# A change to a kernel

A Trainium2 kernel in Tile. Each change is traced through the code before it is run; then its result is given, and at the end why.

## The inputs

From the reference program:

~~~python
D_MODEL = 1024
BATCH = 1
SEQ = 256
DEPTH = 2
GRID_W = 64
CTX_LEN = 256
CHUNK = 128
GM_WIDTH = D_MODEL
GM_GROUPS = 8
GM_GROUP_DIM = GM_WIDTH // GM_GROUPS
DA_HEADS = 8
DA_HEAD_DIM = 64
DA_V_DIM = 2 * DA_HEAD_DIM
DA_QK_WIDTH = DA_HEADS * 2 * DA_HEAD_DIM
DA_V_WIDTH = DA_HEADS * DA_V_DIM
ATTN_BLOCK = 128
ROPE_BASE = 10000.0
RW_HEAD = 64
RW_WIDTH = D_MODEL
RW_HEADS = RW_WIDTH // RW_HEAD
DECAY_LORA = 64
AAA_LORA = 64
GATE_LORA = 160
N_BRANCH = 3
D_FF = ((8 * D_MODEL + 3 * 256 - 1) // (3 * 256)) * 256
RMS_EPS = 1e-6
GN_EPS = 64e-5
GM_COLS = 2 * GM_WIDTH
DA_COLS = 2 * DA_QK_WIDTH + DA_V_WIDTH
RW_COLS = 3 * RW_WIDTH + 2 * DECAY_LORA + 2 * AAA_LORA + GATE_LORA
GATE_COLS = N_BRANCH * D_MODEL
P_TOTAL = GM_COLS + DA_COLS + RW_COLS + GATE_COLS
P_SPLITS = [GM_COLS, GM_COLS + DA_COLS, GM_COLS + DA_COLS + RW_COLS]
kernel_name = 'hybrid_gmlp_diffattn_rwkv7_dit_block'
~~~

The reference program's inputs, by name, type and shape:

~~~text
x: float32 [1, 256, 1024]
c: float32 [1, 1024]
ctx: float32 [1, 256, 1024]
c_ctx: float32 [1024]
ada_w: float32 [2, 1024, 6144]
ada_b: float32 [2, 6144]
norm1_g: float32 [2, 1024]
norm2_g: float32 [2, 1024]
w_in: float32 [2, 1024, 11680]
gm_v_g: float32 [2, 1024]
gm_ws: float32 [2, 8, 128, 128]
gm_bs: float32 [2, 8, 128]
da_q_g: float32 [2, 64]
da_k_g: float32 [2, 64]
da_lambda: float32 [2, 4, 64]
da_subln_g: float32 [2, 128]
rw_mu: float32 [2, 3488]
rw_w0: float32 [2, 2, 1024]
rw_w2: float32 [2, 2, 64, 1024]
rw_a0: float32 [2, 2, 1024]
rw_a2: float32 [2, 2, 64, 1024]
rw_g2: float32 [2, 160, 1024]
rw_kk: float32 [2, 1024]
rw_ka: float32 [2, 1024]
rw_rk: float32 [2, 16, 64]
rw_ln_w: float32 [2, 1024]
rw_ln_b: float32 [2, 1024]
w_br_a: float32 [2, 1024, 1024]
w_br_b: float32 [2, 1024, 1024]
w_br_c: float32 [2, 1024, 1024]
w_o: float32 [2, 1024, 1024]
ffn_wi: float32 [2, 1024, 5632]
ffn_wo: float32 [2, 2816, 1024]
~~~

## The kernel

This version passes the check below. Parts that the changes do not touch are left out, as marked.

~~~python
import math
from contextlib import ExitStack
import numpy as np
import concourse.bass as bass
import concourse.tile as tile
from concourse import mybir
from concourse._compat import with_exitstack
F32 = mybir.dt.float32
F32R = mybir.dt.float32r
AF = mybir.ActivationFunctionType
ALU = mybir.AluOpType
AX = mybir.AxisListType
PSUM = bass.MemoryType.PSUM
DRAM = bass.MemoryType.DRAM
DEPTH = 2
D = 1024
KT = 8
DFF = 2816
FT = 22
CH = 32
NCH = 8
RMS_EPS = 1e-6
GN_EPS = 64e-5
# ... lines 24 to 27 left out
NV = 171
C_ID, C_BO, C_MG, C_MN, C_ML, C_RS = 0, 128, 256, 384, 448, 480
NC_ = 744
def pair_cols(p):
    return [RW0 + 128 * p, RW0 + 1024 + 128 * p, RW0 + 2048 + 128 * p]
# ... lines 33 to 106 left out
def pack_lora(i):
    res = np.zeros((DEPTH, 8, 128, 512), np.float32)
    for l in range(DEPTH):
        for p in range(8):
            s = slice(p * 128, p * 128 + 128)
            res[l, p, :, 0:128] = i["rw_w2"][l][:, :, s].reshape(128, 128)
            res[l, p, :, 128:256] = i["rw_a2"][l][:, :, s].reshape(128, 128)
            res[l, p, :, 256:384] = i["rw_g2"][l][:128, s]
            res[l, p, :32, 384:512] = i["rw_g2"][l][128:, s]
    return res
# ... lines 117 to 122 left out
    slot, s = rr // 32, rr % 32
# ... lines 124 to 136 left out
def rope_tables():
    n = 256
    row = (np.arange(n) // 64).astype(np.float32)
    colp = (np.arange(n) % 64).astype(np.float32)
    inv = (np.float32(10000.0) ** (-np.arange(0, 32, 2, dtype=np.float32) / np.float32(32))).astype(np.float32)
    ang = np.concatenate([row[:, None] * inv, colp[:, None] * inv], -1).astype(np.float32)
    ang = np.concatenate([ang, ang], -1)
    cos, sin = np.cos(ang).T.astype(np.float32), np.sin(ang).T.astype(np.float32)
    sg = np.where(np.arange(64) < 32, -1.0, 1.0).astype(np.float32)[:, None]
    sin = sin * sg
    return np.ascontiguousarray(np.concatenate([np.concatenate([cos, cos], 0), np.concatenate([sin, sin], 0)], 1))
def rev(ap):
    return ap[:, ::-1]
def v8(ap):
    return ap.rearrange("p (j i) -> p j i", i=32)
class Kern:
    def __init__(self, ctx, tc, a, npg=67, dbg=None, stop=None):
        self.tc, self.nc, self.a = tc, tc.nc, a
        self.dbg = dbg or {}
        self.stop = stop
        self.sb = ctx.enter_context(tc.tile_pool(name="sb", bufs=1))
        self.ps = ctx.enter_context(tc.tile_pool(name="ps", bufs=1, space=PSUM))
        self.dr = ctx.enter_context(tc.tile_pool(name="dr", bufs=1, space=DRAM))
        self.npg = npg
        self.n = 0
        self.nhp = 16
        self.wi_ = 0
        self.plan = [u for l in range(DEPTH) for u in plan(l)]
        self.raw, self.hl = {}, {}
        self.dma_i, self.spl_i = 0, 0
        self.use = 0
    def nm(self, s):
        self.n += 1
        return f"{s}_{self.n}"
    def pg(self, s, dt=F32, shape=(128, 512)):
        return self.sb.tile(list(shape), dt, tag="pg", name=self.nm(s), bufs=self.npg)
    def hp(self, s, w=256):
        return self.sb.tile([128, w], F32, tag="hp", name=self.nm(s), bufs=self.nhp)
    def ct(self, s, shape, dt=F32):
        return self.sb.tile(list(shape), dt, tag=s, name=s)
    def sm(self, s, w=8):
        return self.sb.tile([128, w], F32, tag="sm", name=self.nm(s), bufs=24)
    def bank(self, tag, bufs, s, shape=(128, 512)):
        return self.ps.tile(list(shape), F32, tag=tag, name=self.nm(s), bufs=bufs)
    def mm_(self, s="mm"):
        return self.bank("mm", 2, s)
    def rs_(self, s="rs", shape=(128, 512)):
        return self.bank("rs", 2, s, shape)
    def at_(self, s="at", shape=(128, 512)):
        return self.bank("at", 2, s, shape)
    def act(self, out, in_, f=AF.Identity, bias=0.0, scale=1.0, **k):
        return self.nc.scalar.activation(out=out, in_=in_, func=f, bias=bias, scale=scale, **k)
    def tt(self, out, a, b, op=ALU.mult):
        return self.nc.vector.tensor_tensor(out, a, b, op=op)
    def ts(self, out, a, s1, s2=None, op0=ALU.mult, op1=None, eng=None):
        e = eng or self.nc.vector
        if s2 is None:
            return e.tensor_scalar(out, a, s1, None, op0=op0)
        return e.tensor_scalar(out, a, s1, s2, op0=op0, op1=op1)
    def stt(self, out, a, s, b, op0=ALU.mult, op1=ALU.mult):
        return self.nc.vector.scalar_tensor_tensor(out=out, in0=a, scalar=s, in1=b, op0=op0, op1=op1)
    def mm(self, out, lhsT, rhs, start=True, stop=True):
        return self.nc.tensor.matmul(out, lhsT, rhs, start=start, stop=stop)
    def dump(self, name, ap):
        if name in self.dbg:
            self.nc.sync.dma_start(out=self.dbg[name], in_=ap)
    def _dma(self, upto):
        while self.dma_i <= min(upto, len(self.plan) - 1):
            i = self.dma_i
            t = self.sb.tile([128, 1024], F32, tag="wr", name=self.nm("wr"), bufs=2)
            self.nc.sync.dma_start(out=t, in_=self.a["W"][i])
            self.raw[i] = t
            self.dma_i += 1
    def _split(self, upto):
        while self.spl_i <= min(upto, len(self.plan) - 1):
            i = self.spl_i
            self._dma(i + 1)
            if self.plan[i][0] != "ada":
                r = self.raw.pop(i)
                hi = self.sb.tile([128, 1024], F32R, tag="wh", name=self.nm("wh"), bufs=2)
                lo = self.sb.tile([128, 1024], F32R, tag="wl", name=self.nm("wl"), bufs=2)
                self.act(hi, r)
                e = self.nc.gpsimd if i % 3 == 2 else self.nc.vector
                e.tensor_tensor(lo, r, hi.bitcast(F32), op=ALU.subtract)
                self.hl[i] = (hi, lo)
            self.spl_i += 1
    def wget(self, *key):
        i = self.wi_
        assert self.plan[i] == key, (self.plan[i], key)
        self.wi_ += 1
        self._dma(i + 1)
        self._split(i + 1)
        if key[0] == "ada":
            return self.raw.pop(i)
        return self.hl.pop(i)
    def split(self, src, nm, n0=0, n1=512, eng=None):
        hi, lo = self.pg(nm + "h", F32R), self.pg(nm + "l", F32R)
        self.act(hi[:, n0:n1], src)
        (eng or self.nc.vector).tensor_tensor(lo[:, n0:n1], src, hi[:, n0:n1].bitcast(F32), op=ALU.subtract)
        return hi, lo
    def fm(self, key, rhs, n0, n1, box):
        hi, lo = self.wget(*key)
        ps = self.mm_()
        for k in range(8):
            h, w = hi[:, k * 128:k * 128 + 128], lo[:, k * 128:k * 128 + 128]
            xh, xl = rhs[k][0][:, n0:n1], rhs[k][1][:, n0:n1]
            self.mm(ps[:, n0:n1], h, xh, k == 0, False)
            self.mm(ps[:, n0:n1], h, xl, False, False)
            self.mm(ps[:, n0:n1], w, xh, False, k == 7)
            if k == 3:
                yield 1.3 * (n1 - n0) * 5
        box.append(ps)
    def tm(self, key, rhs, nch, box):
        banks = [self.mm_() for _ in range(nch // 2)]
        for h in range(2):
            hi, lo = self.wget(*key, h)
            for c in range(nch):
                o = banks[c // 2][:, (c % 2) * 256:(c % 2) * 256 + 256]
                for k in range(4):
                    xh, xl = (t[:, c * 128:c * 128 + 128] for t in rhs[h * 4 + k])
                    wh, wl = hi[:, k * 256:k * 256 + 256], lo[:, k * 256:k * 256 + 256]
                    st = h == 0 and k == 0 and c % 2 == 0
                    self.nc.tensor.matmul(o, xh, wh, start=st, stop=False, skip_group_check=True)
                    self.nc.tensor.matmul(o, xh, wl, start=False, stop=False, skip_group_check=True)
                    self.nc.tensor.matmul(o, xl, wh, start=False, stop=h == 1 and k == 3, skip_group_check=True)
                yield 1300
        box.append(banks)
    def rsqrt(self, out, v, w, tag):
        y0, y2 = self.hp(tag + "y0", w) if w <= 256 else self.pg(tag + "y0"), self.hp(tag + "y2", w) if w <= 256 else self.pg(tag + "y2")
        y0, y2 = y0[:, :w], y2[:, :w]
        self.act(y0, v, AF.Abs_reciprocal_sqrt)
        self.act(y2, y0, AF.Square)
        self.stt(y2, y2, -0.5, v)
        self.stt(out, y2, 1.5, y0, ALU.add, ALU.mult)
    def norm(self, l, which, x, n, h_out):
        A, B = self.nA[which], self.nB[which]
        ps = self.rs_("nrm")
# ... lines 274 to 281 left out
        for k in range(8):
            xr = self.pg("xr")
            self.tt(xr[:, :n], x[k][:, :n], r[:, :n])
            for s in range(n // 256):
                c = slice(s * 256, s * 256 + 256)
                self.ts(xr[:, c], xr[:, c], A[:, s, k:k + 1], B[:, s, k:k + 1], ALU.mult, ALU.add)
            h_out.append(self.split(xr[:, :n], "h", 0, n))
            yield 0
    def ada_round(self, l, r):
        nc = self.nc
        ps = self.at_("ada")
        for k in range(8):
            u = [self.wget("ada", l, r, k, g) for g in range(2)]
            for g in range(4):
                self.mm(ps[32 * g:32 * g + 32, :], self.sil[:, k, :], u[g // 2][:, (g % 2) * 512:(g % 2) * 512 + 512], k == 0, k == 7)
            yield 800
        t = self.pg("adat")
        self.act(t, ps)
        yield 0
        pt = self.at_("adaT", (128, 4, 128))
        for cc in range(4):
            nc.tensor.transpose(pt[:, cc, :], t[:, cc * 128:cc * 128 + 128], self.ident)
        yield 400
        for v in range(2):
            o = self.mod[l][:, v, r * 16:r * 16 + 16].rearrange("p (g c) -> p g c", c=4)
            i = pt.rearrange("p c (g m) -> p g c m", m=32)[:, :, :, v]
            b = self.vec[l][:, V_ADAB + r * 16:V_ADAB + r * 16 + 16].rearrange("p (g c) -> p g c", c=4)
            self.tt(o, i, b, ALU.add)
        if r == 0:
            self.coef(l, 0, 8, 0, V_N1)
        if r == 1:
            for v in range(2):
                self.ts(self.gh[l][:, 0, v, :], self.mod[l][:, v, 16:24], 0.5)
        if r == 2:
            self.coef(l, 1, 32, 24, V_N2)
            for v in range(2):
                self.ts(self.gh[l][:, 1, v, :], self.mod[l][:, v, 40:48], 0.5)
        yield 0
    def coef(self, l, which, sc, sh, vg):
        for v in range(2):
            self.stt(self.cA[l][:, which, v, :], self.mod[l][:, v, sc:sc + 8], 1.0, self.vec[l][:, vg:vg + 8], ALU.add, ALU.mult)
            self.nc.vector.tensor_copy(self.cB[l][:, which, v, :], self.mod[l][:, v, sh:sh + 8])
    def setup(self):
# ... lines 325 to 365 left out
        self.xsT = [self.dr.tile([16, 128, 32], F32, name=f"xsT{i}", tag=f"xsT{i}") for i in range(2)]
        self.xs = [self.dr.tile([16, 128, 32], F32, name=f"xs{i}", tag=f"xs{i}") for i in range(2)]
        self.ns = [self.dr.tile([16, 128, 32], F32, name=f"ns{i}", tag=f"ns{i}") for i in range(2)]
        for t in self.xsT + self.xs:
            nc.sync.dma_start(out=t.rearrange("j p t -> p j t"), in_=z.rearrange("p (j t) -> p j t", t=32))
        d = lambda n, s: self.dr.tile(s, F32, name=n, tag=n)
        self.d_u, self.d_gv = d("d_u", [8, 128, 512]), d("d_gv", [4, 128, 1024])
        self.d_q, self.d_k, self.d_v = d("d_q", [8, 128, 512]), d("d_k", [8, 128, 512]), d("d_v", [4, 128, 1024])
        self.d_g, self.d_c = d("d_g", [24, 128, 512]), d("d_c", [8, 128, 512])
        self.d_x = d("d_x", [8, 128, 512])
# ... lines 376 to 378 left out
    def shift(self, ps, l, m, n, z):
        d = self.der[l]
        self.act(z[:, :n], ps[:, :n], scale=d[:, m:m + 1])
        pd = self.pad[self.padi % 2]
        self.padi += 1
        g = n // 256
        self.act(pd[:, :g, 1:257], ps[:, :n].rearrange("p (g i) -> p g i", i=256), scale=d[:, 28 + m:29 + m])
        z3 = z[:, :n].rearrange("p (g i) -> p g i", i=256)
        self.tt(z3, z3, pd[:, :g, 0:256], ALU.add)
        self.tt(z3, z3, pd[:, :g, 2:258], ALU.add)
# ... lines 389 to 391 left out
        for i, nm in enumerate(("w", "a", "g", "g2")):
# ... lines 393 to 425 left out
        ps = self.rs_("gg")
# ... lines 427 to 437 left out
        yield 1300
    def pair_colsg(self, l, h, p):
        for i, c in enumerate(pair_cols(p)):
            n = 512 if i or l < DEPTH - 1 else 256
            box = []
            yield from self.fm(("win", l, c), h, 0, n, box)
            t = self.pg("z" + "rkv"[i])
            self.shift(box[0], l, i * 8 + p, n, t)
            self.nc.sync.dma_start(out=self.d_z[p, i][:, :n], in_=t[:, :n])
            yield 2600
        self.z.add(p)
    def prep(self, l, g, seg, out):
        nc = self.nc
# ... lines 451 to 455 left out
        st = {"T": {}, "KBT": {}, "l": l, "g": g, "seg": seg, "full": full}
        while not all(p in self.z and p in self.zp for p in pairs):
            yield "wait"
        zs, kks = [], []
        for p in pairs:
            zt = [self.hp("z" + "rkv"[i]) if i or full else None for i in range(3)]
            for i in range(3):
                if zt[i] is not None:
                    nc.sync.dma_start(out=zt[i], in_=self.d_z[p, i][:, sl])
            zs.append(zt)
        raw, sq, ps = self.pg("kraw"), self.pg("ksq"), self.rs_("kss")
# ... lines 467 to 485 left out
        for q, p in enumerate(pairs):
# ... lines 487 to 503 left out
            for d in range(2):
# ... lines 505 to 509 left out
                cs, E, Ei = (self.sb.tile([128, 264], F32, tag="ep", name=self.nm("ep"), bufs=6) for _ in range(3))
# ... lines 511 to 515 left out
                nc.gpsimd.tensor_copy(st["Pt"][:, (d * 2 + q) * 8:(d * 2 + q) * 8 + 8], E3[:, :, 32])
# ... lines 517 to 521 left out
                KB = self.pg("KB", shape=(128, 8, 2, 32))
                self.tt(KB[:, :, sK, :], v8(kd), Ei3[:, :, 1:33])
                self.stt(KB[:, :, sB, :], v8(kb), 0.5, Ei3[:, :, 1:33])
                T = [self.pg("T", shape=(128, 2, 4, 64)) for _ in range(2)]
# ... lines 526 to 535 left out
                for j in range(8):
                    self.mm(ps[64:128, j, :w], KB[0:64, j, :, :].rearrange("p s i -> p (s i)"), T[j // 4][0:64, 0, j % 4, :w])
                    self.mm(ps[0:64, j, :w], KB[64:128, j, :, :].rearrange("p s i -> p (s i)"), T[j // 4][64:128, 1, j % 4, :w])
                yield 1
                mg = self.cst[:, C_MG + 64 * d:C_MG + 64 * d + w]
                for hf in range(2):
                    js = slice(4 * hf, 4 * hf + 4)
                    self.tt(T[hf][64:128, 0, :, :w], ps[64:128, js, :w], mg[64:128].unsqueeze(1).to_broadcast([64, 4, w]))
                    self.tt(T[hf][0:64, 1, :, :w], ps[0:64, js, :w], mg[0:64].unsqueeze(1).to_broadcast([64, 4, w]))
                N = self.hp("N")
                mn = self.cst[:, C_MN + 32 * d:C_MN + 32 * d + 32]
                self.tt(v8(N), ps[:, :, 0:32], mn.unsqueeze(1).to_broadcast([128, 8, 32]))
                for h in range(2):
                    uq = 3 - (h * 2 + d)
                    nc.sync.dma_start(out=self.ns[q][0:8, 32 * uq:32 * uq + 32, :].rearrange("j p t -> p j t"), in_=v8(N)[32 * uq:32 * uq + 32])
                st["Nt"][q, d] = N
                st["T"][q, d] = T
                pk = self.rs_("pk", (128, 4, 128))
                kbf = KB.rearrange("p j s i -> p (j s i)")
                for m in range(4):
                    nc.tensor.transpose(pk[:, m, :], kbf[:, m * 128:m * 128 + 128], self.ident)
                yield 1
                kt = self.pg("KBT", shape=(128, 4, 2, 64))
                self.act(kt[64:128, :, 1, :], pk[64:128, :, 0:64])
                self.act(kt[64:128, :, 0, :], pk[0:64, :, 0:64])
# ... lines 561 to 564 left out
            if full:
# ... lines 566 to 568 left out
                self.stt(t2, zr, v_[:, V_RK + p:V_RK + p + 1], s)
                ps = self.rs_("bs")
                self.mm(ps[:, 0:256], self.bones, t2)
                yield 1
                self.tt(st["bon"][:, q * 256:q * 256 + 256], ps[:, 0:256], zv)
        L = self.sb.tile([128, 16, 16], F32, tag="L", name=self.nm("L"), bufs=1)
# ... lines 575 to 580 left out
        W = self.lw
        for s in range(14, -1, -1):
            n = 15 - s
            tmp = self.sb.tile([128, 16, 16], F32, tag="ltmp", name=self.nm("ltmp"), bufs=1)
            self.tt(tmp[:, :n, :n], W[:, s + 1:, s + 1:].rearrange("p t c -> p c t"), L[:, s, s + 1:].unsqueeze(1).to_broadcast([128, n, n]))
            nc.vector.tensor_reduce(out=W[:, s, s + 1:], in_=tmp[:, :n, :n], op=ALU.add, axis=AX.X)
            if s % 5 == 0:
                yield 1
        Wt = self.sb.tile([128, 16, 16], F32, tag="Wt", name=self.nm("Wt"), bufs=1)
        self.nc.vector.tensor_copy(Wt, W.rearrange("p a b -> p b a"))
        for src, dst in ((W, self.xsT), (Wt, self.xs)):
            for q in range(2):
                for b in range(2):
                    o = dst[q][0:8].rearrange("j (u r) t -> (j u) r t", r=32)
                    nc.sync.dma_start(out=o[:, 16 * b:16 * b + 16, 16 * b:16 * b + 16], in_=src[q * 64 + b * 32:q * 64 + b * 32 + 32])
        X16T, X16 = self.pg("X16T", shape=(128, 2, 8, 32)), self.pg("X16", shape=(128, 2, 8, 32))
        for q in range(2):
            nc.sync.dma_start(out=X16T[:, q], in_=self.xsT[q][0:8].rearrange("j p t -> p j t"))
            nc.sync.dma_start(out=X16[:, q], in_=self.xs[q][0:8].rearrange("j p t -> p j t"))
        for _ in range(3):
            yield 1
        ps = self.rs_("lv", (128, 2, 8, 32))
        for q in range(2):
            for j in range(8):
                for uq in range(4):
                    r = slice(32 * uq, 32 * uq + 32)
                    d = (3 - uq) % 2
                    self.mm(ps[r, q, j, :], v8(st["Nt"][q, d])[r, j, :], X16[r, q, j, :])
        yield 1
        Wp = self.pg("Wp", shape=(128, 16, 32))
        ml = self.cst[:, C_ML:C_ML + 32].unsqueeze(1).to_broadcast([128, 16, 32])
        self.tt(Wp, ps.rearrange("p q j t -> p (q j) t"), ml)
        yield 1
        ps = self.rs_("lv2", (128, 2, 8, 32))
# ... lines 615 to 623 left out
    def put_v(self, st, j, dst):
        hf, c = divmod(j, 4)
        for hd in range(4):
            h, d = divmod(hd, 2)
            vq = 32 * ((3 - hd) ^ 1)
            self.nc.gpsimd.tensor_copy(dst[vq:vq + 32, hd, :, :], st["V"][d][32 * c:32 * c + 32, :, hf, h, :])
    def chain(self, st, Sn):
# ... lines 631 to 633 left out
        Pt = st["Pt"].rearrange("p (d q j) -> p d q j", d=2, q=2)
        last = st["seg"] == 0
        yy = None
        for j in range(8):
# ... lines 638 to 647 left out
            for q in range(2):
                for hd in range(4):
                    h, d = divmod(hd, 2)
                    r = slice(32 * (3 - hd), 32 * (3 - hd) + 32)
                    self.mm(zc[r, q, :], T[q, d][j // 4][:, h, j % 4, 0:32], cur[:, hd, q, :])
            yield 1
            Z = self.sb.tile([128, 2, 64], F32, tag="Z", name=self.nm("Z"), bufs=2)
            self.nc.vector.tensor_copy(Z, zc)
            yield 1
            for q in range(2):
                for hd in range(4):
                    r = slice(32 * (3 - hd), 32 * (3 - hd) + 32)
                    self.mm(uc[r, q, :], XT[r, q, j, :], Z[r, q, :])
            yield 1
            for hd in range(4):
                r = slice(32 * (3 - hd), 32 * (3 - hd) + 32)
                if hd % 2:
                    self.act(cur[r, hd, :, :], uc[r])
                else:
                    self.nc.vector.tensor_copy(cur[r, hd, :, :], uc[r])
            yield 1
            if not (last and j == 7):
                for q in range(2):
                    for d in range(2):
                        for h in range(2):
                            o, r = slice(64 * h, 64 * h + 64), slice(64 - 64 * h, 128 - 64 * h)
                            self.mm(sc[o, d, q, :], KBT[q, d][r, j // 2, j % 2, :], cur[r, h * 2 + d, q, :])
            if full:
                if j % 4 == 0:
                    yy = self.bank("yy", 1, "yy", (128, 2, 2, 128))
                for q in range(2):
                    for d in range(2):
                        for h in range(2):
                            o = slice(64 * h, 64 * h + 64)
                            self.mm(yy[o, d, q, (j % 4) * 32:(j % 4) * 32 + 32], cur[:, h * 2 + d, q, :], T[q, d][j // 4][:, h, j % 4, 32:64])
            yield 1
            if not (last and j == 7):
                tmp = self.sb.tile([128, 2, 2, 64], F32, tag="stmp", name=self.nm("stmp"), bufs=2)
                self.tt(tmp, sc, Sn[0], ALU.add)
                for h in range(2):
                    r = slice(64 * h, 64 * h + 64)
                    pb = Pt[r, :, :, j].unsqueeze(3).to_broadcast([64, 2, 2, 64])
                    self.tt(nxt[r, 2 * h:2 * h + 2, :, :], tmp[r], pb)
                Sx = self.sb.tile([128, 2, 2, 64], F32, tag="Sn", name=self.nm("Sn"), bufs=2)
                nc.gpsimd.tensor_tensor(Sx, tmp, Pt[:, :, :, j].unsqueeze(3).to_broadcast([128, 2, 2, 64]), op=ALU.mult)
                Sn[0] = Sx
                yield 1
            if full and j % 4 == 3:
                y = st["y"].rearrange("p (q t) -> p q t", q=2)
                if j == 3:
                    self.act(y[:, :, 0:128], yy[:, 0])
                    self.act(y[:, :, 128:256], yy[:, 1, :, ::-1])
                else:
                    self.tt(y[:, :, 128:256], y[:, :, 128:256], yy[:, 0], ALU.add)
                    self.tt(y[:, :, 0:128], y[:, :, 0:128], yy[:, 1, :, ::-1], ALU.add)
                yield 1
    def rw_out(self, st):
        l, g, seg = st["l"], st["g"], st["seg"]
        v_ = self.vec[l]
        sl = slice(seg * 256, seg * 256 + 256)
        y, bon = st["y"], st["bon"]
        ps = self.rs_("gm")
        self.mm(ps, self.bones, y)
        yield 1
        dv = self.pg("gd")
        self.stt(dv, ps, -1.0 / 64, y, ALU.mult, ALU.add)
        sq = self.pg("gsq")
        self.act(sq, dv, AF.Square)
        yield 1
        ps = self.rs_("gv")
        self.mm(ps, self.bones, sq)
        yield 1
        v = self.pg("gvv")
        self.ts(v, ps, 1.0 / 64, GN_EPS, ALU.mult, ALU.add)
        r = self.pg("gr")
        self.rsqrt(r, v, 512, "gn")
        self.tt(dv, dv, r)
        yield 1
        for q in range(2):
            p = 2 * g + q
            c = slice(q * 256, q * 256 + 256)
            o = self.hp("gl")
            self.nc.sync.dma_start(out=o, in_=self.d_gl[p][:, sl])
            self.ts(dv[:, c], dv[:, c], v_[:, V_LNW + p:V_LNW + p + 1], v_[:, V_LNB + p:V_LNB + p + 1], ALU.mult, ALU.add)
            yield 1
            self.tt(dv[:, c], dv[:, c], bon[:, c], ALU.add)
            self.tt(dv[:, c], dv[:, c], o)
            self.nc.sync.dma_start(out=self.d_c[p][:, sl], in_=dv[:, c])
        yield 1
    def rwkv(self, l):
        ready = []
# ... lines 739 to 741 left out
        def preps():
            for i, (g, s) in enumerate(seq):
                while i > done[0] + 1:
                    yield "wait"
                yield from self.prep(l, g, s, ready)
                if s == 0:
                    self.prepped.append(g)
        def chains():
            Sn = [None]
            for i, (g, s) in enumerate(seq):
                while len(ready) <= i:
                    yield "wait"
                if s == 1:
                    Sn[0] = self.sb.tile([128, 2, 2, 64], F32, tag="Sn", name=self.nm("Sn"), bufs=2)
                    self.nc.gpsimd.memset(Sn[0], 0.0)
                    for h in range(2):
                        self.nc.gpsimd.memset(self.svu[self.si % 3][64 * h:64 * h + 64, 2 * h:2 * h + 2, :, :], 0.0)
                yield from self.chain(ready[i], Sn)
                if ready[i]["full"]:
                    outq.append(ready[i])
                done[0] += 1
        def outs():
            n = 8 if l < DEPTH - 1 else 4
            for i in range(n):
                while not outq:
                    yield "wait"
                yield from self.rw_out(outq.pop(0))
        return [chains(), preps(), outs()]
    def other_cols(self, l, h):
        n = 512 if l < DEPTH - 1 else 256
        nc = self.nc
        def fm(c, n_, dst, gate=False):
            box = []
            yield from self.fm(("win", l, c), h, 0, n_, box)
            t = self.pg("ev")
            if gate:
                self.act(t[:, :n_], box[0][:, :n_], AF.Tanh, scale=0.5)
            else:
                self.act(t[:, :n_], box[0][:, :n_])
            nc.sync.dma_start(out=dst[:, :n_], in_=t[:, :n_])
            yield 1300
        def tm(c, n_, dst, g):
            box = []
            yield from self.tm(("wtm", l, c), h, n_ // 128, box)
            for i, b in enumerate(box[0]):
                t = self.pg("evt", shape=(128, 2, 256))
                self.act(t, b.rearrange("p (c n) -> p c n", c=2))
                nc.sync.dma_start(out=dst[2 * i:2 * i + 2, :, g * 256:g * 256 + 256].rearrange("c p n -> p c n"), in_=t)
            yield 100
        for j in range(8):
            yield from fm(GM0 + 128 * j, n, self.d_u[j])
        for g in range(4):
            yield from tm(GM0 + 1024 + 256 * g, n, self.d_gv, g)
        for j in range(8):
            yield from fm(DA0 + 128 * j, n, self.d_q[j])
            yield from fm(DA0 + 1024 + 128 * j, 512, self.d_k[j])
        for g in range(4):
            yield from tm(DA0 + 2048 + 256 * g, 512, self.d_v, g)
        for j in range(24):
            yield from fm(GT0 + 128 * j, n, self.d_g[j], True)
    def gmlp(self, l, ah):
        nc = self.nc
        n = 512 if l < DEPTH - 1 else 256
        nch = n // 128
        ws = [self.pg("ws"), self.pg("ws")]
        bs = [self.pg("bs"), self.pg("bs")]
        vg = [self.pg("vg"), self.pg("vg")]
        for i in range(2):
            nc.sync.dma_start(out=ws[i], in_=self.a["WS"][l][:, i * 512:i * 512 + 512])
            nc.sync.dma_start(out=bs[i], in_=self.a["BS"][l, i * 512:i * 512 + 512].partition_broadcast(128))
            nc.sync.dma_start(out=vg[i], in_=self.a["VG"][l, i * 512:i * 512 + 512].partition_broadcast(128))
        vt = []
        u = []
        for j in range(8):
            t = self.pg("u")
            nc.sync.dma_start(out=t[:, :n], in_=self.d_u[j][:, :n])
            u.append(t)
        sums = self.sm("gs")
        for c in range(nch):
            ts_ = [self.pg("gv"), self.pg("gv")]
            for i in range(2):
                nc.sync.dma_start(out=ts_[i], in_=self.d_gv[c][:, i * 512:i * 512 + 512])
                self.act(ts_[i], ts_[i], AF.Gelu)
                sq = self.pg("gsq")
                self.act(sq, ts_[i], AF.Square, accum_out=sums[:, 2 * c + i:2 * c + i + 1])
            vt.append(ts_)
        for j in range(8):
            self.act(u[j][:, :n], u[j][:, :n], AF.Gelu)
        yield 1
        v = self.sm("gsv")
        s2 = sums.rearrange("p (c i) -> p c i", i=2)
        self.tt(v[:, 0:nch], s2[:, 0:nch, 0], s2[:, 0:nch, 1], ALU.add)
        self.ts(v[:, 0:nch], v[:, 0:nch], 1.0 / D, RMS_EPS, ALU.mult, ALU.add)
        r = self.sm("gr")
        self.rsqrt(r[:, 0:nch], v[:, 0:nch], nch, "g")
        for c in range(nch):
            for i in range(2):
                self.stt(vt[c][i], vt[c][i], r[:, c:c + 1], vg[i])
        yield 1
        for g in range(8):
            ps = self.at_("gf")
            for c in range(nch):
                self.mm(ps[:, c * 128:c * 128 + 128], vt[c][g // 4][:, (g % 4) * 128:(g % 4) * 128 + 128], ws[g // 4][:, (g % 4) * 128:(g % 4) * 128 + 128])
            f = self.pg("f")
            f3 = f[:, :n].rearrange("p (c t) -> p c t", t=128)
            self.tt(f3, ps[:, :n].rearrange("p (c t) -> p c t", t=128), bs[g // 4][:, (g % 4) * 128:(g % 4) * 128 + 128].unsqueeze(1).to_broadcast([128, nch, 128]), ALU.add)
            self.tt(f[:, :n], f[:, :n], u[g][:, :n])
            if f"a{l}" in self.dbg:
                nc.sync.dma_start(out=self.dbg[f"a{l}"][g][:, :n], in_=f[:, :n])
            ah.append(self.split(f[:, :n], "a", 0, n))
            yield 872
    def attn(self, l, bh):
        nc = self.nc
        full = l < DEPTH - 1
        nq = 512 if full else 256
        v_ = self.vec[l]
        lam_init = 0.8 - 0.6 * math.exp(-0.3 * l)
        cs = self.pg("rope")
        nc.sync.dma_start(out=cs, in_=self.a["RO"])
        cos, sin = cs[:, 0:256], cs[:, 256:512]
        pr, nl = self.sm("lam"), self.sm("nlam")
        lam = v_[:, V_LAM:V_LAM + 4]
        self.tt(pr[:, 0:1], lam[:, 0:1], lam[:, 1:2])
        self.tt(pr[:, 1:2], lam[:, 2:3], lam[:, 3:4])
        ps = self.at_("lam")
# ... lines 867 to 869 left out
        sg = self.sm("sg")
        self.ts(sg[:, 0:1], v_[:, V_SUB:V_SUB + 1], 1.0 - lam_init)
        qk = {}
        for hd in range(8):
            for nm, src, n, gcol in (("q", self.d_q, nq, V_QG), ("k", self.d_k, 512, V_KG)):
                t = self.pg(nm)
                nc.sync.dma_start(out=t[:, :n], in_=src[hd][:, :n])
                sq = self.pg("qsq")
                self.act(sq[:, :n], t[:, :n], AF.Square)
                ps = self.at_("qss")
                self.mm(ps[:, :n], self.bones, sq[:, :n])
                yield 858
                v = self.pg("qv")
                self.ts(v[:, :n], ps[:, :n], 1.0 / 64, RMS_EPS, ALU.mult, ALU.add)
                self.rsqrt(sq[:, :n], v[:, :n], n, "q")
                self.stt(t[:, :n], t[:, :n], v_[:, gcol:gcol + 1], sq[:, :n])
# ... lines 886 to 890 left out
                self.tt(t[:, 0:256], t[:, 0:256], rt, ALU.add)
                qk[nm, hd] = t
                yield 0
        ob = []
        for hd in range(8):
            q, k = qk["q", hd], qk["k", hd]
            v = self.pg("v", shape=(128, 4, 128))
            nc.sync.dma_start(out=v, in_=self.d_v[:, :, hd * 128:hd * 128 + 128].rearrange("c p n -> p c n"))
            o = self.pg("o")
            for s in range(nq // 256):
                k0 = 0 if s == 0 else 256
                nk = 512 - k0
                nkt = nk // 128
                pdT = [self.pg("pdT") for _ in range(nkt // 2)]
                for qc in range(2):
                    t0 = s * 256 + qc * 128
                    pp, rr = [], []
                    for c in range(2):
# ... lines 909 to 912 left out
                        mx, p = self.sm("mx"), self.pg("p")
                        nc.vector.tensor_reduce(out=mx[:, 0:1], in_=ps[:, :nk], op=ALU.max, axis=AX.X)
                        self.ts(mx[:, 1:2], mx[:, 0:1], -0.125)
                        self.act(p[:, :nk], ps[:, :nk], AF.Exp, scale=0.125, bias=mx[:, 1:2], accum_out=mx[:, 2:3])
# ... lines 917 to 934 left out
        for hd in range(8):
# ... lines 936 to 940 left out
            yield 858
            self.ts(v[:, :nq], ps[:, :nq], 1.0 / 128, RMS_EPS, ALU.mult, ALU.add)
            self.rsqrt(sq[:, :nq], v[:, :nq], nq, "o")
            self.stt(o[:, :nq], o[:, :nq], sg[:, 0:1], sq[:, :nq])
            if f"b{l}" in self.dbg:
                nc.sync.dma_start(out=self.dbg[f"b{l}"][hd][:, :nq], in_=o[:, :nq])
            bh.append(self.split(o[:, :nq], "b", 0, nq))
            yield 0
    def branch(self, l, b, rhs, m):
        n = 512 if l < DEPTH - 1 else 256
        for j in range(8):
            gt = self.pg("gt")
            self.nc.sync.dma_start(out=gt[:, :n], in_=self.d_g["abc".index(b) * 8 + j][:, :n])
            box = []
            yield from self.fm(("br" + b, l, j), rhs, 0, n, box)
            if b == "a":
                t = self.pg("m")
                self.stt(t[:, :n], gt[:, :n], 1.0, box[0][:, :n], ALU.add, ALU.mult)
                m.append(t)
            else:
                self.stt(gt[:, :n], gt[:, :n], 1.0, box[0][:, :n], ALU.add, ALU.mult)
                self.tt(m[j][:, :n], m[j][:, :n], gt[:, :n], ALU.add)
            yield 1300
    def run(self, gen):
        for _ in gen:
            pass
    def merge(self, main, sides, gap):
        acc = 0.0
        sides = list(sides)
        for cost in main:
            acc += gap if cost == "wait" else cost
            while acc >= gap and sides:
                acc -= gap
# ... lines 974 to 985 left out
    def layer(self, l, x):
# ... lines 987 to 1008 left out
        def main():
            yield from self.lora_cols(l, h)
            for p in range(8):
                yield from self.lora_prod(l, p)
                yield from self.pair_colsg(l, h, p)
            self.zl = None
            yield from self.other_cols(l, h)
        self.merge(main(), self.rwkv(l), 2000)
        if self.stop == f"rw{l}":
            for j in range(8):
                nc.sync.dma_start(out=self.dbg[f"c{l}"][j][:, :n], in_=self.d_c[j][:, :n])
            return None
        h = None
        self.zl = self.svu = None
        def adas():
            yield from self.ada_round(l, 1)
            yield from self.ada_round(l, 2)
        self.run(adas())
        m, ah, bh = [], [], []
        self.run(self.gmlp(l, ah))
        self.run(self.branch(l, "a", ah, m))
        ah = None
        self.run(self.attn(l, bh))
        self.run(self.branch(l, "b", bh, m))
        bh = None
        c = []
        for j in range(8):
            t = self.pg("c")
            nc.sync.dma_start(out=t[:, :n], in_=self.d_c[j][:, :n])
            if f"c{l}" in self.dbg:
                nc.sync.dma_start(out=self.dbg[f"c{l}"][j][:, :n], in_=t[:, :n])
            c.append(self.split(t[:, :n], "c", 0, n))
        self.run(self.branch(l, "c", c, m))
        c = None
        ms = [self.split(m[j][:, :n], "m", 0, n) for j in range(8)]
        m = None
        xn = []
        for j in range(8):
            t = self.pg("x")
            nc.sync.dma_start(out=t[:, :n], in_=(self.a["X"][j] if l == 0 else self.d_x[j])[:, :n])
            xn.append(t)
        def resid(w, j, ps, xs):
            for s in range(n // 256):
                c_ = slice(s * 256, s * 256 + 256)
                self.stt(xs[j][:, c_], ps[:, c_], self.gh[l][:, w, s, j:j + 1], xs[j][:, c_], ALU.mult, ALU.add)
        def wo():
            for j in range(8):
                box = []
                yield from self.fm(("wo", l, j), ms, 0, n, box)
                resid(0, j, box[0], xn)
        self.run(wo())
        ms = None
        if f"x1_{l}" in self.dbg:
            for j in range(8):
                nc.sync.dma_start(out=self.dbg[f"x1_{l}"][j][:, :n], in_=xn[j][:, :n])
        h2, ff = [], []
        for j in range(8):
            nc.sync.dma_start(out=self.d_x[j][:, :n], in_=xn[j][:, :n])
        self.run(self.norm(l, 1, xn, n, h2))
        xn = None
        def ffn_in():
            for j in range(FT):
                b1, b2 = [], []
                yield from self.fm(("wi", l, j), h2, 0, n, b1)
                t = self.pg("ft")
                self.act(t[:, :n], b1[0][:, :n], AF.Tanh, scale=0.5)
                self.stt(t[:, :n], t[:, :n], 1.0, b1[0][:, :n], ALU.add, ALU.mult)
                yield from self.fm(("wi", l, FT + j), h2, 0, n, b2)
                self.tt(t[:, :n], t[:, :n], b2[0][:, :n])
                ff.append(self.split(t[:, :n], "ff", 0, n))
        self.run(ffn_in())
        h2 = None
        if full:
            self.run(self.ada_round(l + 1, 0))
        blocks = []
        u = 0
        xo = []
        for j in range(8):
            t = self.pg("x")
            nc.sync.dma_start(out=t[:, :n], in_=self.d_x[j][:, :n])
            xo.append(t)
            ps = self.mm_("fo")
            for k in range(FT):
                if not blocks:
                    hi, lo = self.wget("fo", l, u)
                    u += 1
                    blocks = [(hi[:, i * 128:i * 128 + 128], lo[:, i * 128:i * 128 + 128]) for i in range(8)]
                bh_, bl_ = blocks.pop(0)
                xh, xl = ff[k][0][:, :n], ff[k][1][:, :n]
# ... lines 1098 to 1119 left out
def host_arrays(i):
    i = {k: np.asarray(v) for k, v in i.items()}
    x = np.concatenate([i["x"][0], i["ctx"][0]], 0).T.reshape(8, 128, 512)
    cv = np.concatenate([i["c"][0].reshape(8, 128).T, i["c_ctx"].reshape(8, 128).T], 1)
    ws = i["gm_ws"].transpose(0, 3, 1, 2).reshape(DEPTH, 128, 1024)
    arr = {
        "W": pack_weights(i), "V": pack_vectors(i), "LO": pack_lora(i), "C": constants(), "RO": rope_tables(),
        "X": x, "cv": cv, "WS": ws, "BS": i["gm_bs"].reshape(DEPTH, 1024), "VG": i["gm_v_g"].reshape(DEPTH, 1024),
    }
    return {k: np.ascontiguousarray(v, dtype=np.float32) for k, v in arr.items()}
@with_exitstack
def build(ctx: ExitStack, tc, a, **k):
    Kern(ctx, tc, a, **k).build()
def kernel(**inputs):
    import concourse.bacc as _bacc
    from concourse.bass_utils import run_bass_kernel_spmd as _run
    nc = _bacc.Bacc("TRN2", target_bir_lowering=False, num_devices=1)
    arrays = host_arrays(inputs)
    a = {k: nc.dram_tensor(k, v.shape, mybir.dt.from_np(v.dtype), kind="ExternalInput").ap() for k, v in arrays.items()}
    a["OUT"] = nc.dram_tensor("OUT", (8, 128, 256), F32, kind="ExternalOutput").ap()
    with tile.TileContext(nc) as tc:
        build(tc, a)
    r = _run(nc, [arrays], core_ids=[0])
    o = np.asarray(r.results[0]["OUT"])
    return np.ascontiguousarray(o.reshape(1024, 256).T).reshape(1, 256, 1024)
~~~

## The check

Each version is built for the chip and then run in the instruction-level simulator with its race detector on. The run must end, and the outputs must be finite and agree with the reference within bounds. A version can fail by a data race, a semaphore race, a deadlock, NaN or inf, wrong values, a read of memory that it has not written, or a refusal by the build. The simulator fills memory that was never written with NaN and refuses most reads of bytes that still belong to an earlier tile. Tile gives a tile its slot at its first write; tiles of one tag take their slots in the order in which the code first writes them, while other ready work may be reordered; a deadlock over slots is found when the kernel is built.

## Change 1, to the kernel above

~~~diff
--- before.py
+++ after.py
@@ -150,14 +150,14 @@
 def v8(ap):
     return ap.rearrange("p (j i) -> p j i", i=32)
 class Kern:
-    def __init__(self, ctx, tc, a, npg=67, dbg=None, stop=None):
+    def __init__(self, ctx, tc, a, npg=47, dbg=None, stop=None):
         self.tc, self.nc, self.a = tc, tc.nc, a
         self.dbg = dbg or {}
         self.stop = stop
         self.sb = ctx.enter_context(tc.tile_pool(name="sb", bufs=1))
         self.ps = ctx.enter_context(tc.tile_pool(name="ps", bufs=1, space=PSUM))
         self.dr = ctx.enter_context(tc.tile_pool(name="dr", bufs=1, space=DRAM))
-        self.npg = npg
+        self.bufs = {"pg": npg, "ph": 16, "pe": 3}
         self.n = 0
         self.nhp = 16
         self.wi_ = 0
@@ -168,8 +168,8 @@
     def nm(self, s):
         self.n += 1
         return f"{s}_{self.n}"
-    def pg(self, s, dt=F32, shape=(128, 512)):
-        return self.sb.tile(list(shape), dt, tag="pg", name=self.nm(s), bufs=self.npg)
+    def pg(self, s, dt=F32, shape=(128, 512), tag="pg"):
+        return self.sb.tile(list(shape), dt, tag=tag, name=self.nm(s), bufs=self.bufs[tag])
     def hp(self, s, w=256):
         return self.sb.tile([128, w], F32, tag="hp", name=self.nm(s), bufs=self.nhp)
     def ct(self, s, shape, dt=F32):
@@ -200,6 +200,9 @@
     def dump(self, name, ap):
         if name in self.dbg:
             self.nc.sync.dma_start(out=self.dbg[name], in_=ap)
+    def gload(self, **k):
+        with self.tc.issue_after(self.gate.ins):
+            return self.nc.sync.dma_start(**k)
     def _dma(self, upto):
         while self.dma_i <= min(upto, len(self.plan) - 1):
             i = self.dma_i
@@ -230,7 +233,8 @@
             return self.raw.pop(i)
         return self.hl.pop(i)
     def split(self, src, nm, n0=0, n1=512, eng=None):
-        hi, lo = self.pg(nm + "h", F32R), self.pg(nm + "l", F32R)
+        tag = "ph" if nm in ("h", "a", "b", "c", "m") else "pg"
+        hi, lo = self.pg(nm + "h", F32R, tag=tag), self.pg(nm + "l", F32R, tag=tag)
         self.act(hi[:, n0:n1], src)
         (eng or self.nc.vector).tensor_tensor(lo[:, n0:n1], src, hi[:, n0:n1].bitcast(F32), op=ALU.subtract)
         return hi, lo
@@ -295,7 +299,7 @@
             for g in range(4):
                 self.mm(ps[32 * g:32 * g + 32, :], self.sil[:, k, :], u[g // 2][:, (g % 2) * 512:(g % 2) * 512 + 512], k == 0, k == 7)
             yield 800
-        t = self.pg("adat")
+        t = self.pg("adat", tag="pe")
         self.act(t, ps)
         yield 0
         pt = self.at_("adaT", (128, 4, 128))
@@ -441,7 +445,7 @@
             n = 512 if i or l < DEPTH - 1 else 256
             box = []
             yield from self.fm(("win", l, c), h, 0, n, box)
-            t = self.pg("z" + "rkv"[i])
+            t = self.pg("z" + "rkv"[i], tag="pe")
             self.shift(box[0], l, i * 8 + p, n, t)
             self.nc.sync.dma_start(out=self.d_z[p, i][:, :n], in_=t[:, :n])
             yield 2600
@@ -551,7 +555,9 @@
                 st["Nt"][q, d] = N
                 st["T"][q, d] = T
                 pk = self.rs_("pk", (128, 4, 128))
-                kbf = KB.rearrange("p j s i -> p (j s i)")
+                KP = self.pg("KP", shape=(128, 8, 64))
+                nc.gpsimd.tensor_tensor(KP, KB.rearrange("p j s i -> p j (s i)"), E3[:, :, 32:33].to_broadcast([128, 8, 64]), op=ALU.mult)
+                kbf = KP.rearrange("p j i -> p (j i)")
                 for m in range(4):
                     nc.tensor.transpose(pk[:, m, :], kbf[:, m * 128:m * 128 + 128], self.ident)
                 yield 1
@@ -596,7 +602,7 @@
         X16T, X16 = self.pg("X16T", shape=(128, 2, 8, 32)), self.pg("X16", shape=(128, 2, 8, 32))
         for q in range(2):
             nc.sync.dma_start(out=X16T[:, q], in_=self.xsT[q][0:8].rearrange("j p t -> p j t"))
-            nc.sync.dma_start(out=X16[:, q], in_=self.xs[q][0:8].rearrange("j p t -> p j t"))
+            self.rw_last = self.nc.sync.dma_start(out=X16[:, q], in_=self.xs[q][0:8].rearrange("j p t -> p j t"))
         for _ in range(3):
             yield 1
         ps = self.rs_("lv", (128, 2, 8, 32))
@@ -661,10 +667,7 @@
             yield 1
             for hd in range(4):
                 r = slice(32 * (3 - hd), 32 * (3 - hd) + 32)
-                if hd % 2:
-                    self.act(cur[r, hd, :, :], uc[r])
-                else:
-                    self.nc.vector.tensor_copy(cur[r, hd, :, :], uc[r])
+                self.nc.vector.tensor_copy(cur[r, hd, :, :], uc[r])
             yield 1
             if not (last and j == 7):
                 for q in range(2):
@@ -682,14 +685,13 @@
                             self.mm(yy[o, d, q, (j % 4) * 32:(j % 4) * 32 + 32], cur[:, h * 2 + d, q, :], T[q, d][j // 4][:, h, j % 4, 32:64])
             yield 1
             if not (last and j == 7):
-                tmp = self.sb.tile([128, 2, 2, 64], F32, tag="stmp", name=self.nm("stmp"), bufs=2)
-                self.tt(tmp, sc, Sn[0], ALU.add)
+                sp = self.sb.tile([128, 2, 2, 64], F32, tag="sp", name=self.nm("sp"), bufs=2)
+                nc.gpsimd.tensor_tensor(sp, Sn[0], Pt[:, :, :, j].unsqueeze(3).to_broadcast([128, 2, 2, 64]), op=ALU.mult)
                 for h in range(2):
                     r = slice(64 * h, 64 * h + 64)
-                    pb = Pt[r, :, :, j].unsqueeze(3).to_broadcast([64, 2, 2, 64])
-                    self.tt(nxt[r, 2 * h:2 * h + 2, :, :], tmp[r], pb)
+                    self.tt(nxt[r, 2 * h:2 * h + 2, :, :], sc[r], sp[r], ALU.add)
                 Sx = self.sb.tile([128, 2, 2, 64], F32, tag="Sn", name=self.nm("Sn"), bufs=2)
-                nc.gpsimd.tensor_tensor(Sx, tmp, Pt[:, :, :, j].unsqueeze(3).to_broadcast([128, 2, 2, 64]), op=ALU.mult)
+                self.tt(Sx, sc, sp, ALU.add)
                 Sn[0] = Sx
                 yield 1
             if full and j % 4 == 3:
@@ -701,6 +703,14 @@
                     self.tt(y[:, :, 128:256], y[:, :, 128:256], yy[:, 0], ALU.add)
                     self.tt(y[:, :, 0:128], y[:, :, 0:128], yy[:, 1, :, ::-1], ALU.add)
                 yield 1
+    def hi(self, gen, off=20000):
+        while True:
+            try:
+                with self.tc.high_priority(offset=off):
+                    v = next(gen)
+            except StopIteration:
+                return
+            yield v
     def rw_out(self, st):
         l, g, seg = st["l"], st["g"], st["seg"]
         v_ = self.vec[l]
@@ -756,7 +766,7 @@
                     self.nc.gpsimd.memset(Sn[0], 0.0)
                     for h in range(2):
                         self.nc.gpsimd.memset(self.svu[self.si % 3][64 * h:64 * h + 64, 2 * h:2 * h + 2, :, :], 0.0)
-                yield from self.chain(ready[i], Sn)
+                yield from self.hi(self.chain(ready[i], Sn))
                 if ready[i]["full"]:
                     outq.append(ready[i])
                 done[0] += 1
@@ -773,7 +783,7 @@
         def fm(c, n_, dst, gate=False):
             box = []
             yield from self.fm(("win", l, c), h, 0, n_, box)
-            t = self.pg("ev")
+            t = self.pg("ev", tag="pe")
             if gate:
                 self.act(t[:, :n_], box[0][:, :n_], AF.Tanh, scale=0.5)
             else:
@@ -784,7 +794,7 @@
             box = []
             yield from self.tm(("wtm", l, c), h, n_ // 128, box)
             for i, b in enumerate(box[0]):
-                t = self.pg("evt", shape=(128, 2, 256))
+                t = self.pg("evt", shape=(128, 2, 256), tag="pe")
                 self.act(t, b.rearrange("p (c n) -> p c n", c=2))
                 nc.sync.dma_start(out=dst[2 * i:2 * i + 2, :, g * 256:g * 256 + 256].rearrange("c p n -> p c n"), in_=t)
             yield 100
@@ -807,20 +817,20 @@
         bs = [self.pg("bs"), self.pg("bs")]
         vg = [self.pg("vg"), self.pg("vg")]
         for i in range(2):
-            nc.sync.dma_start(out=ws[i], in_=self.a["WS"][l][:, i * 512:i * 512 + 512])
-            nc.sync.dma_start(out=bs[i], in_=self.a["BS"][l, i * 512:i * 512 + 512].partition_broadcast(128))
-            nc.sync.dma_start(out=vg[i], in_=self.a["VG"][l, i * 512:i * 512 + 512].partition_broadcast(128))
+            self.gload(out=ws[i], in_=self.a["WS"][l][:, i * 512:i * 512 + 512])
+            self.gload(out=bs[i], in_=self.a["BS"][l, i * 512:i * 512 + 512].partition_broadcast(128))
+            self.gload(out=vg[i], in_=self.a["VG"][l, i * 512:i * 512 + 512].partition_broadcast(128))
         vt = []
         u = []
         for j in range(8):
             t = self.pg("u")
-            nc.sync.dma_start(out=t[:, :n], in_=self.d_u[j][:, :n])
+            self.gload(out=t[:, :n], in_=self.d_u[j][:, :n])
             u.append(t)
         sums = self.sm("gs")
         for c in range(nch):
             ts_ = [self.pg("gv"), self.pg("gv")]
             for i in range(2):
-                nc.sync.dma_start(out=ts_[i], in_=self.d_gv[c][:, i * 512:i * 512 + 512])
+                self.gload(out=ts_[i], in_=self.d_gv[c][:, i * 512:i * 512 + 512])
                 self.act(ts_[i], ts_[i], AF.Gelu)
                 sq = self.pg("gsq")
                 self.act(sq, ts_[i], AF.Square, accum_out=sums[:, 2 * c + i:2 * c + i + 1])
@@ -857,7 +867,7 @@
         v_ = self.vec[l]
         lam_init = 0.8 - 0.6 * math.exp(-0.3 * l)
         cs = self.pg("rope")
-        nc.sync.dma_start(out=cs, in_=self.a["RO"])
+        self.gload(out=cs, in_=self.a["RO"])
         cos, sin = cs[:, 0:256], cs[:, 256:512]
         pr, nl = self.sm("lam"), self.sm("nlam")
         lam = v_[:, V_LAM:V_LAM + 4]
@@ -873,7 +883,7 @@
         for hd in range(8):
             for nm, src, n, gcol in (("q", self.d_q, nq, V_QG), ("k", self.d_k, 512, V_KG)):
                 t = self.pg(nm)
-                nc.sync.dma_start(out=t[:, :n], in_=src[hd][:, :n])
+                self.gload(out=t[:, :n], in_=src[hd][:, :n])
                 sq = self.pg("qsq")
                 self.act(sq[:, :n], t[:, :n], AF.Square)
                 ps = self.at_("qss")
@@ -895,7 +905,7 @@
         for hd in range(8):
             q, k = qk["q", hd], qk["k", hd]
             v = self.pg("v", shape=(128, 4, 128))
-            nc.sync.dma_start(out=v, in_=self.d_v[:, :, hd * 128:hd * 128 + 128].rearrange("c p n -> p c n"))
+            self.gload(out=v, in_=self.d_v[:, :, hd * 128:hd * 128 + 128].rearrange("c p n -> p c n"))
             o = self.pg("o")
             for s in range(nq // 256):
                 k0 = 0 if s == 0 else 256
@@ -950,7 +960,7 @@
         n = 512 if l < DEPTH - 1 else 256
         for j in range(8):
             gt = self.pg("gt")
-            self.nc.sync.dma_start(out=gt[:, :n], in_=self.d_g["abc".index(b) * 8 + j][:, :n])
+            self.gload(out=gt[:, :n], in_=self.d_g["abc".index(b) * 8 + j][:, :n])
             box = []
             yield from self.fm(("br" + b, l, j), rhs, 0, n, box)
             if b == "a":
@@ -1025,6 +1035,7 @@
             yield from self.ada_round(l, 2)
         self.run(adas())
         m, ah, bh = [], [], []
+        self.gate = self.rw_last
         self.run(self.gmlp(l, ah))
         self.run(self.branch(l, "a", ah, m))
         ah = None
@@ -1034,7 +1045,7 @@
         c = []
         for j in range(8):
             t = self.pg("c")
-            nc.sync.dma_start(out=t[:, :n], in_=self.d_c[j][:, :n])
+            self.gload(out=t[:, :n], in_=self.d_c[j][:, :n])
             if f"c{l}" in self.dbg:
                 nc.sync.dma_start(out=self.dbg[f"c{l}"][j][:, :n], in_=t[:, :n])
             c.append(self.split(t[:, :n], "c", 0, n))
@@ -1045,7 +1056,7 @@
         xn = []
         for j in range(8):
             t = self.pg("x")
-            nc.sync.dma_start(out=t[:, :n], in_=(self.a["X"][j] if l == 0 else self.d_x[j])[:, :n])
+            self.gload(out=t[:, :n], in_=(self.a["X"][j] if l == 0 else self.d_x[j])[:, :n])
             xn.append(t)
         def resid(w, j, ps, xs):
             for s in range(n // 256):
@@ -1070,7 +1081,7 @@
             for j in range(FT):
                 b1, b2 = [], []
                 yield from self.fm(("wi", l, j), h2, 0, n, b1)
-                t = self.pg("ft")
+                t = self.pg("ft", tag="pe")
                 self.act(t[:, :n], b1[0][:, :n], AF.Tanh, scale=0.5)
                 self.stt(t[:, :n], t[:, :n], 1.0, b1[0][:, :n], ALU.add, ALU.mult)
                 yield from self.fm(("wi", l, FT + j), h2, 0, n, b2)
@@ -1084,7 +1095,7 @@
         u = 0
         xo = []
         for j in range(8):
-            t = self.pg("x")
+            t = self.pg("x", tag="ph")
             nc.sync.dma_start(out=t[:, :n], in_=self.d_x[j][:, :n])
             xo.append(t)
             ps = self.mm_("fo")
~~~

### Trace

1. The hunks, in order:
 - `npg` goes 67 to 47, and `self.bufs` adds tag "ph" (16) and "pe" (3). `pg` takes a tag.
 - `gload` is new: a sync-queue DMA under `issue_after(self.gate.ins)`.
 - `split` sends names h, a, b, c, m to "ph".
 - "adat", z, "ev", "evt" and "ft" go to "pe".
 - `prep` gains tile `KP`, a GpSimd product of KB with `E3[:, :, 32:33]`, and transposes KP instead of KB.
 - The X16 load is recorded in `self.rw_last`.
 - In `chain`, all four `cur` copies go to VectorE. `stmp` is replaced by `sp`, `Sx` moves to VectorE, and `hi` raises priority.
 - `gmlp`, `attn`, `branch` and `layer` use `gload`. The gate is set before `gmlp`, and the second "x" goes to "ph".

2. Space. A "pg", "ph" or "pe" slot is 2 KiB per partition. Before there were 67, and now 47 + 16 + 3 = 66. `stmp` (two slots of 1 KiB) becomes `sp` (two slots of 1 KiB). The total shrinks, so space cannot be the new refusal.

3. Arithmetic of the state update. Before: `tmp = sc + Sn`, then `nxt = tmp * P` with P = `Pt[..., j]`. Now: `sp = Sn * P`, and `sc` is added unscaled. The question is whether `sc` already carries P. KP multiplies KB on partition = channel by `E3[:, j, 32]`, and `Pt` columns `(d*2+q)*8 ..` are copied from `E3[:, :, 32]` in the same (q, d) trip. KBT is built only from `pk`, the transposes of KP, so each column of KBT carries its own channel's factor. For h=0, `sc[0:64, d, q]` uses rows 64:128 of KBT, filled from `pk[64:128, :, 0:64]`, channels 0:64. Those are the partitions where Pt h=0 lies. Then P·(sc + Sn) = sc' + sp, and both `nxt` and `Sx` get it.

4. Does the other use of KB change? The products `KB[0:64, j]` against T in the masked block precede and keep unscaled KB. Only `kbf` is redirected, and its printed readers are the four transposes. KP viewed "p j i -> p (j i)" gives 512 columns with index j·64 + (s i), the same as the old `p (j s i)`. Column blocks m=0 to 3 cover j = 2m, 2m+1, as before.

5. Is E still alive when KP reads it? E comes from tag "ep", 6 bufs, three per (q, d) trip. A later tile that takes E's slot writes only after the tracked KP read. E is 264 = 8·33 columns, and `E3[:, :, 32]` is read into Pt earlier, so 32:33 exists. Lines 517-521 and 526-535 are left out; nothing printed rewrites E.

6. Operand legality. KP: KB, E3 and KP are SBUF tiles, so GpSimd meets no PSUM (the Trainium skill's PSUM page bars it there). `sp`: Sn and Pt are SBUF. `Sx` and `nxt`: VectorE with `sc` in PSUM and `sp` in SBUF, one PSUM tensor input, which that page allows. The old GpSimd `Sx` read `tmp`, not PSUM, so the move to VectorE was required and was made. The `cur` copies read PSUM `uc[r]` and write [32, 2, 64] in SBUF on VectorE.

7. `nxt` shapes: `sc[r]` is [64, 2, 2, 64] as (d, q, col), `sp[r]` is the same, and the target `nxt[r, 2h:2h+2]` has hd = 2h+d, then q. These match. First trip: Sn is memset to 0, so `sp` = 0. Middle trips: `sp` reads the previous `Sx`. Last: at seg 0, j=7 the block is skipped, as is the `sc` matmul. `sp` is written whole before either read. Tag "Sn" has 2 bufs: the old one is read by `sp`, and the new one is then written to the other slot.

8. "ph" in layer 0. `norm` fills 8 × 2 = 16 with h, read until `other_cols` ends. `gmlp` then writes 16 "a" tiles; these wait for h readers, all earlier in the code. "b" comes after branch a, "c" after branch b, "m" after branch c, and h2 after `wo`. Each generation's last reader precedes the next generation's first write, so no cycle forms.

9. "ph" with `xo`. The 8 "x" tiles take slots after h2's last reader in `ffn_in`. If they are the next layer's x, its `norm` needs 16 while 8 are held. At k the two splits come after `self.tt(xr, x[k], r)`, the last printed read of x[k]. On the printed reads alone, free before the splits at k is 8 − 2k + (k+1) = 9 − k: 9 at k=0, 5 at k=4, 2 at k=7. Two are needed, so on that count it fits exactly. The later residual does not hold x, because `xn` is reloaded by `gload` from `d_x`. Lines 1098 to 1119 and 987 to 1008 are left out.

10. "pg" in the feed-forward part. `ff` holds 22 × 2 = 44; name "ff" is not in the "ph" list. "ft" lies in "pe", `adat` in "pe", and `xo` in "ph". 44 ≤ 47, and `xn` dies at `norm` and its store. The number 47 allows this phase.

11. "pg" in attention: m 8, rope 1, q/k 16, o up to 8, v 1, pdT 2, p and temporaries. That is about 40 before q/k retire head by head. `gmlp`: 6 + 8 u + 8 gv and a few. Both fit.

12. "pg" in the merged rwkv phase. Printed persistents for one prep: T 8, KBT 4. V, y and bon are allocated in left-out lines, and XT is set there; if each V is one page, near 17 in all. Two in flight make 34. `rw_out` adds dv, sq, v, r, y0, y2 (6), plus an older y and bon. Prep's tail adds X16T, X16, Wp, or earlier KB and KP. That is about 45 to 46 against 47. Before, 67 minus 16 for h left 51, out of which z, ev and evt also came. The margin is thin, and `lora_cols` tiles are not printed, so the count cannot be completed; no cycle is shown.

13. "pe" with 3. z, ev and evt are written, stored and done. "ft" spans the second `fm` call but holds one slot, and `adat` is short. Nothing holds three while asking for a fourth.

14. The gate. `rw_last` is overwritten at each q of each prep, so by `self.gate = self.rw_last` it is the layer's last X16 load. Every `gload` comes later in the code and on the same sync queue. The edge points backwards, and the X16 load depends on no gated load, since "pg" first writes keep code order. No cycle follows. The edge orders issue only; data dependences on `d_u`, `d_gv` and the others stay tracked.

15. Priority. `hi` enters the context only around `next(gen)`, so other generators are not raised, and StopIteration ends it. It changes ready order only; slots of a tag are still taken in code order, and readers keep their dependences.

16. Weighing. The riskiest new access is KP's late read of `E3[:, :, 32:33]` together with the unscaled `sc` add, closed by the same-trip Pt copy and by KBT's transposes of KP. The remaining risk is slot exhaustion of "pg" in the merged phase, which is not demonstrated. The forecast is a pass.

Verdict before the run: it passes the check (chance of passing: 75 in 100).

### Result

The version passed the check.

## Why change 1 passed

A near version deadlocked:

~~~text
DeadlockException: Deadlock detected!
Tile x_2978_16932 (needed by I-16933, InstDMACopy from kernel.py::1099) is waiting for a slot of tag 'pg' of pool 'sb' (bufs=47); all of that tag's slots are held by ffh_2693_15113, ffh_2704_15183, ffh_2715_15253, ffh_2726_15323, ffh_2737_15393, ffh_2748_15463, ffh_2759_15533, ffh_2770_15603, ffh_2781_15673, ffh_2792_15743, ffh_2803_15813, ffh_2814_15883, ffh_2825_15953, ffh_2836_16023, ffh_2847_16093, ffh_2858_16163, ffh_2869_16233, ffh_2880_16303, ffh_2891_16373, ffh_2902_16443, ffh_2913_16513, ffh_2922_16579, ffl_2694_15114, ffl_2705_15184, ffl_2716_15254, ffl_2727_15324, ffl_2738_15394, ff [cut]
[cut]
~~~

From that version to this one:

~~~diff
--- before.py
+++ after.py
@@ -300,5 +300,5 @@
                 self.mm(ps[32 * g:32 * g + 32, :], self.sil[:, k, :], u[g // 2][:, (g % 2) * 512:(g % 2) * 512 + 512], k == 0, k == 7)
             yield 800
-        t = self.pg("adat")
+        t = self.pg("adat", tag="pe")
         self.act(t, ps)
         yield 0
@@ -1082,5 +1082,5 @@
                 b1, b2 = [], []
                 yield from self.fm(("wi", l, j), h2, 0, n, b1)
-                t = self.pg("ft")
+                t = self.pg("ft", tag="pe")
                 self.act(t[:, :n], b1[0][:, :n], AF.Tanh, scale=0.5)
                 self.stt(t[:, :n], t[:, :n], 1.0, b1[0][:, :n], ALU.add, ALU.mult)
@@ -1096,5 +1096,5 @@
         xo = []
         for j in range(8):
-            t = self.pg("x")
+            t = self.pg("x", tag="ph")
             nc.sync.dma_start(out=t[:, :n], in_=self.d_x[j][:, :n])
             xo.append(t)
~~~

The tightest place is the `fo` loop. `ff` holds 22 × 2 = 44 slots of "pg". The printed start of the loop reads `ff[k][0][:, :n], ff[k][1][:, :n]` for all k in every j, so none of them is free before the last j. With 47 slots, three remain, while the loop makes eight "x" tiles kept in `xo`.

`t = self.pg("x", tag="ph")` puts those eight among 16 slots whose h2 readers all stand earlier in the code.

In the near version "x" was in "pg". The message says tile `x_2978_16932` waits for tag 'pg' (bufs=47), with `ffh` tiles and `ffl` tiles as holders. The list is cut; 47 − 44 = 3 further holders are likely earlier "x" tiles, making this the fourth. The wait closes: ff is needed by the matmuls of later j, which need one of the two "mm" banks, and a bank is freed only by its `resid`, which needs its "x" tile. The rule, a slot count that must cover tiles live together, comes from code and message.

`adat` and `ft` are short-lived: 44 + 1 = 45 fits 47, so moving "x" is the deciding line (not run separately). The kernel before had 67 slots: 44 + 8 = 52 fitted there.

On a chip. No chip run of this version is shown, and a pass in the simulator leaves that open.

The trace in hindsight. The forecast was right. Steps 9 and 10 decided it: 44 ff pages in 47, with `xo` in "ph". Step 9's recount, on the printed reads alone, gives 9 − k free, two at k=7, two needed.

Step 3 is false in "filled from `pk[64:128, :, 0:64]`": that feeds only index 1 (odd j); index 0 comes from `pk[0:64, :, 0:64]`. The conclusion stands, since both use channel columns 0:64.

Step 12 rested on left-out lines and a guess ("about 45 to 46"); the pass settles that the build found no cycle there, not the count. Step 9 also rested on left-out lines for how `xo` is used. Step 16 named KP's read as riskiest; the near version's run points at the ff and "x" pages instead.

To carry over. When a shared tag's slot count is cut, count for each phase the tiles held together until its last trip, here 44 ff pages plus eight kept "x" pages, and check which tag every tile written inside that phase uses.
